# Transformer block with stick-breaking attention, HGRN recurrence, gating and Strassen-Winograd FFN

A Trainium2 kernel in Tile, and a series of changes to it. Each change is traced through the code, then its result is given.

The kernel normalises the input, then interleaves attention heads, recurrent heads and gate projections through Python generators that `run` advances by progress. In the projections and the FFN, fp32 operands are split into a high and a low float32r part, and three matmuls per product accumulate in a PSUM bank. Branch outputs, gates, the residual and the FFN activations go through DRAM tiles between phases, while the FFN uses seven-product Winograd schemes over block quarters. Pools are opened and closed as phases change, so later pools reuse bytes of earlier ones on the left and right sides of SBUF. Tracked accesses to tiles, slots and banks order the engines, and no semaphore is written by hand.

## The inputs

The reference program's inputs, by name, type and shape:

~~~text
x: float32 [1, 1024, 1024]
norm1_g: float32 [1, 1024]
w_in: float32 [1, 1024, 5632]
q_norm_g: float32 [1, 64]
k_norm_g: float32 [1, 64]
lb_table: float32 [2, 512]
hg_norm_g: float32 [1, 128]
w_branch: float32 [1, 1024, 1024]
w_out: float32 [1, 1024, 1024]
norm2_g: float32 [1, 1024]
w_ffn_gate: float32 [1, 1024, 2816]
w_ffn_up: float32 [1, 1024, 2816]
w_ffn_down: float32 [1, 2816, 1024]
~~~

## The kernel

This version passes the check below.

~~~python
from contextlib import ExitStack
import concourse.bass as bass
import concourse.tile as tile
from concourse import mybir
from concourse._compat import with_exitstack
from concourse.masks import make_identity
F32 = mybir.dt.float32
F32R = mybir.dt.float32r
I8 = mybir.dt.int8
U8 = mybir.dt.uint8
AF = mybir.ActivationFunctionType
ALU = mybir.AluOpType
PSUM = bass.MemoryType.PSUM
DRAM = bass.MemoryType.DRAM
P = 128
S = 1024
D = 1024
KT = D // P
HALF = 512
NFT = 22
NP = NFT // 2
EPS = 1e-6
NEG = -float(2.0**100)
LEVELS = [64, 32, 16, 8, 4, 2, 1]
GROUP = 3
ORDER = [1, 6, 2, 5, 7, 4, 3]
NGATE = 10
NT = 9
NA = 8
V_N1, V_N2, V_Q, V_K, V_HG, V_LB = 0, 8, 16, 17, 18, 19
V_W = 27
@with_exitstack
def hybrid_block(ctx: ExitStack, tc, xT, wi, wb, wo, wg, wu, wd, vec, outT):
    nc = tc.nc
    nc.scalar.preload_act_table_set("natural_log_exp_and_others")
    const = ctx.enter_context(tc.tile_pool(name="const", bufs=1))
    wpool = ctx.enter_context(tc.tile_pool(name="wpool", bufs=4))
    psum_st = ExitStack()
    psum = psum_st.enter_context(tc.tile_pool(name="psum", bufs=2, space=PSUM))
    dpool = ctx.enter_context(tc.tile_pool(name="dpool", bufs=1, space=DRAM))
    def bank(tag, bufs):
        return psum.tile([P, 512], F32, tag=tag, bufs=bufs, name=tag)
    def pj():
        return bank("pj", 2)
    def pz():
        return bank("z", 3)
    def pm():
        return bank("ms", 3)
    vt = const.tile([P, V_W], F32, name="vt")
    nc.sync.dma_start(vt, vec)
    def load_w(src, pool=None):
        t = (pool or wpool).tile([P, 1024], F32, tag="w", bufs=2, name="w32")
        nc.sync.dma_start(t, src)
        return t
    def split(src, pool=None, hi_eng="act", tags=("oh", "ol")):
        pool = pool or wpool
        hi = pool.tile([P, 512], F32R, tag=tags[0], name=tags[0])
        lo = pool.tile([P, 512], F32R, tag=tags[1], name=tags[1])
        if hi_eng == "pool":
            nc.gpsimd.tensor_scalar(hi, src, 1.0, 0.0, op0=ALU.mult, op1=ALU.add)
        else:
            nc.scalar.copy(hi, src)
        nc.vector.tensor_tensor(lo, src, hi.bitcast(F32), op=ALU.subtract)
        return hi, lo
    def get_w(src, hi_eng="act"):
        t = load_w(src)
        return [split(t[:, 512 * i:512 * i + 512], hi_eng=hi_eng) for i in range(2)]
    c1 = ExitStack()
    const1 = c1.enter_context(tc.tile_pool(name="const1", bufs=1, side="right"))
    ident = const1.tile([P, P], F32, name="ident")
    ident_r = const1.tile([P, P], F32R, name="ident_r")
    ones_r = const.tile([P, P], F32R, name="ones_r")
    bones_r = const1.tile([P, P], F32R, name="bones_r")
    mask_r = const1.tile([P, P], F32R, name="mask_r")
    eps_t = const.tile([P, 1], F32, name="eps_t")
    one_t = const.tile([P, 1], F32, name="one_t")
    qg = const.tile([P, 1], F32, name="qg")
    lb = const.tile([P, 4], F32, name="lb")
    omlb = const.tile([P, 4], F32, name="omlb")
    nomlb = const.tile([P, 4], F32, name="nomlb")
    lvl_mask = []
    nc.vector.memset(eps_t, EPS)
    nc.vector.memset(one_t, 1.0)
    def setup(sp):
        make_identity(nc, ident)
        nc.vector.tensor_copy(ident_r, ident)
        t2 = sp.tile([P, P], F32, tag="t2", name="t2")
        nc.vector.memset(t2, 0.0)
        nc.vector.memset(t2[0:64, 0:64], 1.0)
        nc.vector.memset(t2[64:128, 64:128], 1.0)
        nc.vector.tensor_copy(bones_r, t2)
        t3 = sp.tile([P, P], F32, tag="t2", name="t3")
        nc.gpsimd.memset(t3, NEG)
        nc.gpsimd.affine_select(
            out=t3, in_=t3, pattern=[[1, P]], compare_op=ALU.is_ge, fill=0.0,
            base=0, channel_multiplier=-1)
        nc.vector.tensor_copy(mask_r, t3)
        for m in LEVELS:
            mk = const1.tile([P, 4, 64 // m, m], I8, name=f"mk{m}")
            nc.gpsimd.memset(mk, 1.0)
            nc.gpsimd.affine_select(
                out=mk, in_=mk, pattern=[[0, 4], [-2 * m, 64 // m], [0, m]],
                compare_op=ALU.is_ge, fill=0.0, base=0, channel_multiplier=1)
            nc.gpsimd.affine_select(
                out=mk, in_=mk, pattern=[[0, 4], [2 * m, 64 // m], [0, m]],
                compare_op=ALU.is_ge, fill=0.0, base=m - 1, channel_multiplier=-1)
            lvl_mask.append(mk.bitcast(U8))
        nc.vector.tensor_scalar(qg, vt[:, V_Q:V_Q + 1], 0.125, None, op0=ALU.mult)
        l0, l1 = vt[:, V_LB:V_LB + 4], vt[:, V_LB + 4:V_LB + 8]
        mx = sp.tile([P, 4], F32, tag="mx", name="mx")
        e0 = sp.tile([P, 4], F32, tag="e0", name="e0")
        e1 = sp.tile([P, 4], F32, tag="e1", name="e1")
        nc.vector.tensor_tensor(mx, l0, l1, op=ALU.max)
        nc.vector.tensor_tensor(e0, l0, mx, op=ALU.subtract)
        nc.vector.tensor_tensor(e1, l1, mx, op=ALU.subtract)
        nc.scalar.activation(e0, e0, AF.Exp)
        nc.scalar.activation(e1, e1, AF.Exp)
        nc.vector.tensor_tensor(e1, e0, e1, op=ALU.add)
        nc.vector.reciprocal(e1, e1)
        nc.vector.tensor_tensor(lb, e0, e1, op=ALU.mult)
        nc.vector.tensor_scalar(omlb, lb, -1.0, 1.0, op0=ALU.mult, op1=ALU.add)
        nc.vector.tensor_scalar(nomlb, omlb, -1.0, None, op0=ALU.mult)
    def hs(h):
        return slice(h * HALF, (h + 1) * HALF)
    def mm3(out, w, kts, a, h, first=True, last=True):
        n = len(kts)
        for i, (kw, ka) in enumerate(kts):
            hi, lo = w[kw // 4]
            ws = slice(kw % 4 * P, (kw % 4 + 1) * P)
            nc.tensor.matmul(out, hi[:, ws], a[ka][0][:, hs(h)], start=first and i == 0, stop=False)
            nc.tensor.matmul(out, hi[:, ws], a[ka][1][:, hs(h)], start=False, stop=False)
            nc.tensor.matmul(out, lo[:, ws], a[ka][0][:, hs(h)], start=False,
                             stop=last and i == n - 1)
    full = [(k, k) for k in range(KT)]
    def rstd_of(dst, ss, n):
        nc.scalar.activation(dst, ss, AF.Ln, bias=eps_t, scale=1.0 / n)
        nc.scalar.activation(dst, dst, AF.Exp, scale=-0.5)
    def a_set(pool):
        return [(pool.tile([P, S], F32R, name=f"ah{k}"), pool.tile([P, S], F32R, name=f"al{k}"))
                for k in range(KT)]
    o_d = [dpool.tile([P, S], F32, name=f"o_d{i}") for i in range(KT)]
    sig_d = [dpool.tile([P, S], F32, name=f"sig_d{i}") for i in range(2 * KT)]
    act_d = [dpool.tile([P, 4 * HALF], F32, name=f"act_d{i}") for i in range(NP)]
    h_d = [dpool.tile([P, S], F32, name=f"h_d{i}") for i in range(KT)]
    xst = ExitStack()
    xn = a_set(xst.enter_context(tc.tile_pool(name="xnp", bufs=1)))
    wfirst = []
    pre = ExitStack()
    pp = pre.enter_context(tc.tile_pool(name="prep", bufs=1))
    pt = pre.enter_context(tc.tile_pool(name="prept", bufs=3))
    ones = pp.tile([P, P], F32, name="ones")
    nc.vector.memset(ones, 1.0)
    nc.vector.tensor_copy(ones_r, ones)
    x32 = [pp.tile([P, S], F32, name=f"x32_{k}") for k in range(KT)]
    for h in range(2):
        for k in range(KT):
            nc.sync.dma_start(x32[k][:, hs(h)], xT[k][:, hs(h)])
        if h == 0:
            raw = [load_w(wi[c]) for c in (0, 4)]
    for h in range(2):
        acc = pt.tile([P, HALF], F32, tag="acc", name="acc")
        for k in range(KT):
            if k == 0:
                nc.scalar.activation(acc, x32[k][:, hs(h)], AF.Square)
            else:
                sq = pt.tile([P, HALF], F32, tag="sq", name="sq")
                nc.scalar.activation(sq, x32[k][:, hs(h)], AF.Square)
                nc.vector.tensor_tensor(acc, acc, sq, op=ALU.add)
        ss = pm()
        nc.tensor.matmul(ss, ones, acc, start=True, stop=True)
        rstd_of(acc, ss, D)
        if h == 0:
            for t in raw:
                wfirst.append([split(t[:, 512 * i:512 * i + 512], hi_eng="pool") for i in range(2)])
        for k in range(KT):
            y = pt.tile([P, HALF], F32, tag="sq", name="y")
            g = vt[:, V_N1 + k:V_N1 + k + 1]
            if k in (2, 5, 7):
                nc.gpsimd.tensor_scalar(y, x32[k][:, hs(h)], g, None, op0=ALU.mult)
                nc.gpsimd.tensor_tensor(y, y, acc, op=ALU.mult)
            else:
                nc.vector.scalar_tensor_tensor(y, x32[k][:, hs(h)], g, acc, op0=ALU.mult,
                                               op1=ALU.mult)
            hi, lo = xn[k]
            nc.scalar.copy(hi[:, hs(h)], y)
            nc.vector.tensor_tensor(lo[:, hs(h)], y, hi[:, hs(h)].bitcast(F32), op=ALU.subtract)
    setup(pp)
    pre.close()
    with ExitStack() as st1:
        stk = st1.enter_context(tc.tile_pool(name="stk", bufs=1, reuse_waits="tile"))
        att = st1.enter_context(tc.tile_pool(name="att", bufs=3, reuse_waits="tile"))
        hgp = st1.enter_context(tc.tile_pool(name="hgp", bufs=1, reuse_waits="tile"))
        def sigmoid_parts(x, tmp, tag):
            a = tmp(tag)
            nc.scalar.activation(a, x, AF.Abs)
            nc.scalar.activation(a, a, AF.Exp, scale=-1.0)
            nc.scalar.activation(a, a, AF.Ln, bias=one_t)
            nc.vector.scalar_tensor_tensor(a, x, 0.0, a, op0=ALU.min, op1=ALU.subtract)
            nc.scalar.activation(a, a, AF.Exp)
            return a
        def proj(col):
            w = get_w(wi[col], "pool")
            for h in range(2):
                ps = pj()
                mm3(ps, w, full, xn, h)
                yield h, ps
        def qk_half(x, g, hi, lo, h):
            sq = att.tile([P, HALF], F32, tag="aa", bufs=NA, name="qsq")
            nc.scalar.activation(sq, x, AF.Square)
            sh = att.tile([P, HALF], F32R, tag="th", bufs=2, name="qsh")
            sl = att.tile([P, HALF], F32R, tag="tl", bufs=2, name="qsl")
            nc.gpsimd.tensor_scalar(sh, sq, 1.0, 0.0, op0=ALU.mult, op1=ALU.add)
            nc.vector.tensor_tensor(sl, sq, sh.bitcast(F32), op=ALU.subtract)
            ss = pm()
            nc.tensor.matmul(ss, bones_r, sh, start=True, stop=False)
            nc.tensor.matmul(ss, bones_r, sl, start=False, stop=True)
            rstd_of(sq, ss, 64)
            nc.vector.scalar_tensor_tensor(x, x, g, sq, op0=ALU.mult, op1=ALU.mult)
            nc.scalar.copy(hi[:, hs(h)], x)
            nc.vector.tensor_tensor(lo[:, hs(h)], x, hi[:, hs(h)].bitcast(F32), op=ALU.subtract)
        def att_in(j, out):
            nat, gain = {}, {"q": qg, "k": vt[:, V_K:V_K + 1]}
            for nm in "qk":
                nat[nm] = (stk.tile([P, S], F32R, tag="h" + nm, name="nat_hi"),
                           stk.tile([P, S], F32R, tag="l" + nm, name="nat_lo"))
            if j == 0:
                order = [(nm, h) for h in range(2) for nm in "qk"]
                ws = dict(zip("qk", wfirst))
            else:
                order = [(nm, h) for nm in "qk" for h in range(2)]
                ws = {}
            for nm, h in order:
                if nm not in ws:
                    ws[nm] = get_w(wi[j if nm == "q" else 4 + j], "pool")
                ps = pj()
                mm3(ps, ws[nm], full, xn, h)
                x = att.tile([P, HALF], F32, tag="aa", bufs=NA, name="qx")
                nc.scalar.copy(x, ps)
                qk_half(x, gain[nm], nat[nm][0], nat[nm][1], h)
                yield
            vx = stk.tile([P, S], F32, tag="vx", name="vx")
            for h, ps in proj(8 + j):
                nc.scalar.copy(vx[:, hs(h)], ps)
                yield
            out["nat"], out["vx"] = nat, vx
        def att_stack(data):
            nat = data["nat"]
            qs = [stk.tile([P, S], F32R, tag=f"qs{e}", name=f"qs{e}") for e in range(2)]
            ks = [[stk.tile([P, S], F32R, tag=f"ks{e}{i}", name=f"ks{e}{i}")
                   for i in range(2)] for e in range(2)]
            for e in range(2):
                for i in range(2):
                    nc.sync.dma_start(qs[e][64 * i:64 * i + 64].bitcast(F32),
                                      nat["q"][i][64 * e:64 * e + 64].bitcast(F32))
                for i in range(2):
                    for d in range(2):
                        nc.sync.dma_start(ks[e][i][64 * d:64 * d + 64].bitcast(F32),
                                          nat["k"][i][64 * e:64 * e + 64].bitcast(F32))
            vx = data["vx"]
            vv = stk.tile([P, 8, 4, 64], F32R, tag="vv", name="vv")
            for h in range(2):
                tp = pm()
                for b in range(4):
                    c = (4 * h + b) * P
                    nc.tensor.transpose(tp[:, b * P:(b + 1) * P], vx[:, c:c + P], ident)
                tv = tp.rearrange("p (b e d) -> p b e d", b=4, e=2)
                nc.scalar.copy(vv[:, 4 * h:4 * h + 4, 0:4:3, :], tv)
                nc.vector.tensor_tensor(
                    vv[:, 4 * h:4 * h + 4, 1:3, :], tv,
                    vv[:, 4 * h:4 * h + 4, 0:4:3, :].bitcast(F32), op=ALU.subtract)
            data["qs"], data["ks"], data["vv"] = qs, ks, vv
        def attention(j, data):
            qs, ks, vv = data["qs"], data["ks"], data["vv"]
            for sb in range(4):
                ot = att.tile([P, 256], F32, tag="ot", bufs=2, name="ot")
                for e in range(2):
                    wt = {}
                    for tb in (2 * sb, 2 * sb + 1):
                        n = (tb + 1) * P
                        spans = [(0, n)] if n <= 512 else [(512, n), (0, 512)]
                        prev = None
                        for c0, c1 in spans:
                            w = c1 - c0
                            z = pz()[:, :w]
                            q = qs[e][:, tb * P:(tb + 1) * P]
                            diag = c1 == n
                            nc.tensor.matmul(z, q, ks[e][0][:, c0:c1], start=True, stop=False)
                            nc.tensor.matmul(z, q, ks[e][1][:, c0:c1], start=False, stop=not diag)
                            if diag:
                                nc.tensor.matmul(z[:, w - P:w], ident_r, mask_r, start=False,
                                                 stop=True)
                            a = att.tile([P, 512], F32, tag="aa", bufs=NA, name="aa")[:, :w]
                            nc.scalar.activation(a, z, AF.Abs)
                            nc.scalar.activation(a, a, AF.Exp, scale=-1.0)
                            nc.scalar.activation(a, a, AF.Ln, bias=one_t)
                            nc.vector.scalar_tensor_tensor(a, z, 0.0, a, op0=ALU.max, op1=ALU.add)
                            c = att.tile([P, 512], F32, tag="aa", bufs=NA, name="cc")[:, :w]
                            nc.vector.tensor_tensor_scan(
                                c[:, ::-1], a[:, ::-1], a[:, ::-1],
                                0.0 if prev is None else prev[:, 0:1],
                                op0=ALU.add, op1=ALU.max)
                            prev = c
                            y = att.tile([P, 512], F32, tag="ww", bufs=5, name="ww")[:, :w]
                            nc.vector.tensor_tensor(y, z, c, op=ALU.subtract)
                            nc.scalar.activation(y, y, AF.Exp)
                            wt[(tb, c0 // 512)] = y
                            yield w / 18432.0
                    pv = pm()[:, :256]
                    for p in range(sb + 1):
                        tp = pm()
                        for bi, b in enumerate((2 * p, 2 * p + 1)):
                            for ti, tb in enumerate((2 * sb, 2 * sb + 1)):
                                if b > tb:
                                    continue
                                off = 256 * bi + (P * ti if b <= 2 * sb else 0)
                                src = wt[(tb, b // 4)]
                                nc.tensor.transpose(tp[:, off:off + P],
                                                    src[:, (b % 4) * P:(b % 4) * P + P], ident)
                        w = 512 if p < sb else 384
                        th = att.tile([P, 512], F32R, tag="th", bufs=2, name="th")
                        tl = att.tile([P, 512], F32R, tag="tl", bufs=2, name="tl")
                        nc.scalar.copy(th[:, :w], tp[:, :w])
                        nc.vector.tensor_tensor(tl[:, :w], tp[:, :w], th[:, :w].bitcast(F32),
                                                op=ALU.subtract)
                        for bi, b in enumerate((2 * p, 2 * p + 1)):
                            ncol = 256 if b <= 2 * sb else P
                            lh = vv[:, b, 2 * e:2 * e + 2, :].rearrange("p a d -> p (a d)")
                            for r in (th, tl):
                                nc.tensor.matmul(
                                    pv[:, 256 - ncol:256], lh, r[:, 256 * bi:256 * bi + ncol],
                                    start=b == 0 and r is th,
                                    stop=b == 2 * sb + 1 and r is tl)
                        yield w / 18432.0
                    tmp = att.tile([P, 256], F32, tag="pvt", bufs=1, name="pvt")
                    own, oth = slice(64 * e, 64 * e + 64), slice(64 - 64 * e, 128 - 64 * e)
                    nc.scalar.copy(tmp[own], pv[oth])
                    nc.vector.tensor_tensor(ot[own], pv[own], tmp[own], op=ALU.add)
                nc.sync.dma_start(o_d[j][:, sb * 256:(sb + 1) * 256], ot)
        def tl(tag, shape=(P, HALF), dt=F32, bufs=1):
            if tuple(shape) == (P, HALF) and tag[0] != "x":
                return hgp.tile(list(shape), dt, tag="t", bufs=NT, name=tag)
            return hgp.tile(list(shape), dt, tag=tag, bufs=bufs, name=tag)
        def hg_in(hd, xs, names):
            for nm in names:
                for h, ps in proj({"q": 12, "f": 16, "i": 20, "g": 24}[nm] + hd):
                    x = tl("x" + nm, bufs=2)
                    nc.scalar.copy(x, ps)
                    xs[nm, h] = x
                    yield
        def hgrn(hd, xs):
            lbs, oml, nom = lb[:, hd:hd + 1], omlb[:, hd:hd + 1], nomlb[:, hd:hd + 1]
            state = None
            step = 1.0 / 28
            for h in range(2):
                sf = sigmoid_parts(xs["f", h], tl, "sf")
                lf = tl("lf")
                nc.scalar.activation(lf, sf, AF.Ln, bias=lbs, scale=oml)
                key = tl("key")
                nc.vector.tensor_scalar(key, sf, nom, oml, op0=ALU.mult, op1=ALU.add)
                bb = tl("bb")
                for c in range(4):
                    cs = slice(c * P, (c + 1) * P)
                    nc.vector.tensor_tensor_scan(bb[:, cs], lf[:, cs], lf[:, cs], 0.0,
                                                 op0=ALU.add, op1=ALU.min)
                yield step
                sq = sigmoid_parts(xs["q", h], tl, "sf")
                q = tl("q")
                nc.vector.tensor_tensor(q, xs["q", h], sq, op=ALU.mult)
                yield step
                qe = tl("qe")
                nc.scalar.activation(qe, bb, AF.Exp)
                nc.vector.tensor_tensor(qe, qe, q, op=ALU.mult)
                b3 = bb.rearrange("p (c t) -> p c t", t=P)
                blast = tl("bl", (P, 4))
                nc.scalar.activation(blast, b3[:, :, P - 1], AF.Exp)
                kd = tl("kd")
                nc.vector.tensor_tensor(kd.rearrange("p (c t) -> p c t", t=P),
                                        b3[:, :, P - 1:P].to_broadcast([P, 4, P]), b3,
                                        op=ALU.subtract)
                nc.scalar.activation(kd, kd, AF.Exp)
                nc.vector.tensor_tensor(kd, kd, key, op=ALU.mult)
                yield step
                vtok, ktok = tl("vtok"), tl("ktok")
                for src, dst in ((xs["i", h], vtok), (kd, ktok)):
                    tp = pm()
                    for c in range(4):
                        nc.tensor.transpose(tp[:, c * P:(c + 1) * P], src[:, c * P:(c + 1) * P],
                                            ident)
                    nc.scalar.copy(dst, tp)
                yield step
                at = tl("at")
                dg = pm()
                for c in range(4):
                    cs = slice(c * P, (c + 1) * P)
                    nc.tensor.matmul(dg[:, cs], key[:, cs], q[:, cs], start=True, stop=True)
                nc.vector.tensor_tensor(
                    at.rearrange("p (c t) -> p c t", t=P), dg.rearrange("p (c t) -> p c t", t=P),
                    ident.rearrange("p (o t) -> p o t", o=1).to_broadcast([P, 4, P]), op=ALU.mult)
                yield step
                for li, m in enumerate(LEVELS):
                    nb = HALF // (2 * m)
                    bv = bb.rearrange("p (n u m) -> p n u m", u=2, m=m)
                    ref = bv[:, :, 0, m - 1:m]
                    dl = tl("dl")
                    dv = dl.rearrange("p (n m) -> p n m", m=2 * m)
                    nc.vector.tensor_tensor(
                        dv, bb.rearrange("p (n m) -> p n m", m=2 * m),
                        ref.to_broadcast([P, nb, 2 * m]), op=ALU.subtract)
                    nc.scalar.activation(dl, dl, AF.Abs)
                    nc.scalar.activation(dl, dl, AF.Exp, scale=-1.0)
                    ql = tl("ql", (P, HALF // 2), bufs=2)
                    nc.vector.tensor_tensor(
                        ql.rearrange("p (n m) -> p n m", m=m),
                        q.rearrange("p (n u m) -> p n u m", u=2, m=m)[:, :, 1, :],
                        dl.rearrange("p (n u m) -> p n u m", u=2, m=m)[:, :, 1, :], op=ALU.mult)
                    nc.vector.tensor_tensor(dl, dl, key, op=ALU.mult)
                    lv = pm()[:, :256]
                    for c in range(4):
                        nc.tensor.matmul(lv[:, c * 64:(c + 1) * 64], dl[:, c * P:(c + 1) * P],
                                         ql[:, c * 64:(c + 1) * 64], start=True, stop=True)
                    nc.vector.copy_predicated(
                        at.rearrange("p (n u m) -> p n u m", u=2, m=m)[:, :, 1, :],
                        lvl_mask[li].rearrange("p c n m -> p (c n) m"),
                        lv.rearrange("p (n m) -> p n m", m=m))
                    yield step
                op = pm()
                for c in range(4):
                    cs = slice(c * P, (c + 1) * P)
                    if state is not None:
                        nc.tensor.matmul(op[:, cs], state, qe[:, cs], start=True, stop=False)
                    nc.tensor.matmul(op[:, cs], vtok[:, cs], at[:, cs], start=state is None,
                                     stop=True)
                    ds_ = pm()[:, :P]
                    nc.tensor.matmul(ds_, ktok[:, cs], vtok[:, cs], start=True, stop=True)
                    new = tl("state", (P, P), bufs=2)
                    if state is None:
                        nc.vector.tensor_copy(new, ds_)
                    else:
                        nc.vector.scalar_tensor_tensor(new, state, blast[:, c:c + 1], ds_,
                                                       op0=ALU.mult, op1=ALU.add)
                    state = new
                yield step
                o = tl("o")
                nc.scalar.copy(o, op)
                sq = tl("osq")
                nc.scalar.activation(sq, o, AF.Square)
                sh, sl = tl("osh", dt=F32R), tl("osl", dt=F32R)
                nc.gpsimd.tensor_scalar(sh, sq, 1.0, 0.0, op0=ALU.mult, op1=ALU.add)
                nc.vector.tensor_tensor(sl, sq, sh.bitcast(F32), op=ALU.subtract)
                ss = pm()
                nc.tensor.matmul(ss, ones_r, sh, start=True, stop=False)
                nc.tensor.matmul(ss, ones_r, sl, start=False, stop=True)
                rstd_of(sq, ss, P)
                nc.vector.scalar_tensor_tensor(o, o, vt[:, V_HG:V_HG + 1], sq, op0=ALU.mult,
                                               op1=ALU.mult)
                sg = sigmoid_parts(xs["g", h], tl, "sg")
                nc.vector.tensor_tensor(sg, sg, xs["g", h], op=ALU.mult)
                nc.vector.tensor_tensor(o, o, sg, op=ALU.mult)
                nc.sync.dma_start(o_d[4 + hd][:, hs(h)], o)
                yield step
        def gate(i, tmp):
            for h, ps in proj(28 + i):
                x = tmp("xf", bufs=2)
                nc.scalar.copy(x, ps)
                s = sigmoid_parts(x, tmp, "sg")
                nc.sync.dma_start(sig_d[i][:, hs(h)], s)
                yield
        def chain(gens, n):
            for g in gens:
                for _ in g:
                    yield 1.0 / n
        def run(gens):
            prog = [0.0] * len(gens)
            live = set(range(len(gens)))
            while live:
                i = min(live, key=lambda k: prog[k])
                try:
                    prog[i] += next(gens[i])
                except StopIteration:
                    live.discard(i)
        pdat = [dict() for _ in range(4)]
        hdat = [dict() for _ in range(4)]
        run([chain([att_in(0, pdat[0]), hg_in(0, hdat[0], "fqi")], 12)])
        for u in range(4):
            att_stack(pdat[u])
            nxt = [hg_in(u, hdat[u], "g")]
            if u < 3:
                nxt += [att_in(u + 1, pdat[u + 1]), hg_in(u + 1, hdat[u + 1], "fqi")]
                n = 14
            else:
                nxt += [gate(i, tl) for i in range(NGATE)]
                n = 2 + 2 * NGATE
            run([attention(u, pdat[u]), hgrn(u, hdat[u]), chain(nxt, n)])
    c1.close()
    st2 = ExitStack()
    op_ = st2.enter_context(tc.tile_pool(name="opool", bufs=1, side="right", reuse_waits="tile"))
    mt = st2.enter_context(tc.tile_pool(name="mt", bufs=2, side="right", reuse_waits="tile"))
    oo = []
    for k in range(KT):
        t = mt.tile([P, S], F32, tag="ld", bufs=2, name="o32")
        nc.sync.dma_start(t, o_d[k])
        hi = op_.tile([P, S], F32R, name=f"oh{k}")
        lo = op_.tile([P, S], F32R, name=f"ol{k}")
        nc.scalar.copy(hi, t)
        nc.vector.tensor_tensor(lo, t, hi.bitcast(F32), op=ALU.subtract)
        oo.append((hi, lo))
    for i in range(NGATE, 2 * KT):
        for _ in gate(i, lambda t, bufs=2: mt.tile([P, HALF], F32, tag=t, bufs=2, name=t)):
            pass
    xst.close()
    mst = ExitStack()
    mx = a_set(mst.enter_context(tc.tile_pool(name="mxp", bufs=1, reuse_waits="tile")))
    for i in range(KT):
        w = get_w(wb[i])
        s0 = mt.tile([P, S], F32, tag="s0", bufs=1, name="s0")
        s1 = mt.tile([P, S], F32, tag="s1", bufs=1, name="s1")
        nc.sync.dma_start(s0, sig_d[i])
        nc.sync.dma_start(s1, sig_d[KT + i])
        for h in range(2):
            y0, y1 = pj(), pz()
            mm3(y0, w, full[:4], oo, h)
            mm3(y1, w, full[4:], oo, h)
            t0 = mt.tile([P, HALF], F32, tag="t0", name="t0")
            t1 = mt.tile([P, HALF], F32, tag="t1", name="t1")
            nc.vector.tensor_tensor(t0, y0, s0[:, hs(h)], op=ALU.mult)
            nc.vector.tensor_tensor(t1, y1, s1[:, hs(h)], op=ALU.mult)
            nc.vector.tensor_tensor(t0, t0, t1, op=ALU.add)
            nc.scalar.copy(mx[i][0][:, hs(h)], t0)
            nc.vector.tensor_tensor(mx[i][1][:, hs(h)], t0, mx[i][0][:, hs(h)].bitcast(F32),
                                    op=ALU.subtract)
    st2.close()
    fst = ExitStack()
    fpool = fst.enter_context(tc.tile_pool(name="fpool", bufs=1, side="right", reuse_waits="tile"))
    fop = {p: [None] * 4 for p in ORDER}
    rr = [fpool.tile([P, HALF], F32, name=f"rr{h}") for h in range(2)]
    def ft(dt, name):
        return fpool.tile([P, HALF], dt, tag="f", bufs=56, name=name)
    def b_ops(blk, make):
        b11, b12, b21, b22 = blk
        make(1, b11)
        make(2, b21)
        make(3, b22)
        nc.vector.tensor_tensor(b22, b22, b12, op=ALU.subtract)
        make(7, b22)
        nc.vector.tensor_tensor(b12, b12, b11, op=ALU.subtract)
        make(5, b12)
        nc.gpsimd.tensor_tensor(b11, b22, b11, op=ALU.add)
        make(6, b11)
        nc.gpsimd.tensor_tensor(b21, b21, b11, op=ALU.subtract)
        make(4, b21)
    with tc.tile_pool(name="wot", bufs=4, reuse_waits="tile") as ot_:
        ss = [pm(), pm()]
        for i in range(4):
            blk = {}
            def tmp(name):
                if i < 3:
                    return ft(F32, name)
                return ot_.tile([P, HALF], F32, tag="x", bufs=7, name=name)
            for e in range(2):
                k = i + 4 * e
                w = get_w(wo[k])
                for h in range(2):
                    xx = tmp("xx")
                    nc.sync.dma_start(xx, xT[k][:, hs(h)])
                    ps = pj()
                    mm3(ps, w, full, mx, h)
                    nc.vector.tensor_tensor(xx, ps, xx, op=ALU.add)
                    nc.sync.dma_start(h_d[k][:, hs(h)], xx)
                    y = tmp("yy")
                    nc.gpsimd.tensor_scalar(y, xx, vt[:, V_N2 + k:V_N2 + k + 1], None,
                                            op0=ALU.mult)
                    blk[e, h] = y
                    sq = tmp("sq")
                    nc.scalar.activation(sq, xx, AF.Square)
                    sh, sl = split(sq)
                    nc.tensor.matmul(ss[h], ones_r, sh, start=i == 0 and e == 0, stop=False)
                    nc.tensor.matmul(ss[h], ones_r, sl, start=False, stop=i == 3 and e == 1)
            def make(p, src):
                hi, lo = ft(F32R, "fh"), ft(F32R, "fl")
                nc.scalar.copy(hi, src)
                nc.vector.tensor_tensor(lo, src, hi.bitcast(F32), op=ALU.subtract)
                fop[p][i] = (hi, lo)
            b_ops((blk[0, 0], blk[0, 1], blk[1, 0], blk[1, 1]), make)
        for h in range(2):
            rstd_of(rr[h], ss[h], D)
    mst.close()
    psum_st.close()
    psum2 = ctx.enter_context(tc.tile_pool(name="psum2", bufs=8, space=PSUM, reuse_waits="tile"))
    def fb():
        return psum2.tile([P, 512], F32, tag="f", name="f")
    def a_ops(pool, a11, a12, a21, a22):
        ops = {1: split(a11, pool)}
        s2 = pool.tile([P, 512], F32, tag="s2", bufs=2, name="s2")
        nc.gpsimd.tensor_tensor(a21, a11, a21, op=ALU.subtract)
        nc.gpsimd.tensor_tensor(s2, a22, a21, op=ALU.subtract)
        ops[6] = split(s2, pool)
        ops[2] = split(a12, pool)
        nc.gpsimd.tensor_tensor(a11, s2, a11, op=ALU.add)
        ops[5] = split(a11, pool)
        ops[7] = split(a21, pool)
        ops[4] = split(a22, pool)
        nc.gpsimd.tensor_tensor(a12, a12, s2, op=ALU.subtract)
        ops[3] = split(a12, pool)
        return ops
    def prod(out, a, bl, start):
        n = len(bl)
        for k in range(n):
            ws = slice(k * P, (k + 1) * P)
            nc.tensor.matmul(out, a[0][:, ws], bl[k][0], start=start and k == 0, stop=False, skip_group_check=True)
            nc.tensor.matmul(out, a[0][:, ws], bl[k][1], start=False, stop=False, skip_group_check=True)
            nc.tensor.matmul(out, a[1][:, ws], bl[k][0], start=False, stop=k == n - 1, skip_group_check=True)
    with ExitStack() as sta:
        wA = sta.enter_context(tc.tile_pool(name="wA", bufs=6, reuse_waits="tile"))
        fa = sta.enter_context(tc.tile_pool(name="fa", bufs=2, reuse_waits="tile"))
        def left(pool, src, p):
            ta, tb = load_w(src[p], pool), load_w(src[p + NP], pool)
            return a_ops(pool, ta[:, :512], ta[:, 512:], tb[:, :512], tb[:, 512:])
        def winograd(a, c):
            x, y, z = fb(), fb(), fb()
            p1 = fa.tile([P, HALF], F32, tag="p1", name="p1")
            prod(x, a[1], fop[1], True)
            nc.scalar.copy(p1, x)
            prod(y, a[6], fop[6], True)
            nc.vector.tensor_tensor(c[:, 1], y, p1, op=ALU.add)
            prod(x, a[2], fop[2], False)
            prod(z, a[5], fop[5], True)
            prod(y, a[7], fop[7], False)
            nc.vector.tensor_tensor(c[:, 3], y, p1, op=ALU.add)
            nc.vector.tensor_tensor(c[:, 3], z, c[:, 3], op=ALU.add)
            prod(y, a[4], fop[4], False)
            nc.vector.tensor_tensor(c[:, 2], y, p1, op=ALU.add)
            prod(z, a[3], fop[3], False)
            nc.vector.tensor_tensor(c[:, 1], z, c[:, 1], op=ALU.add)
            return x
        ag = left(wpool, wg, 0)
        for p in range(NP):
            g = fa.tile([P, 4, HALF], F32, tag="g", bufs=1, name="g")
            au = left(wA, wu, p)
            x = winograd(ag, g)
            nc.vector.tensor_tensor(g[:, 0], x, rr[0], op=ALU.mult)
            for b in range(1, 4):
                nc.gpsimd.tensor_tensor(g[:, b], g[:, b], rr[b % 2], op=ALU.mult)
            for b in range(4):
                nc.scalar.activation(g[:, b], g[:, b], AF.Silu)
            for b in range(4):
                nc.gpsimd.tensor_tensor(g[:, b], g[:, b], rr[b % 2], op=ALU.mult)
            c = fa.tile([P, 4, HALF], F32, tag="c", bufs=1, name="c")
            if p + 1 < NP:
                ag = left(wpool, wg, p + 1)
            x = winograd(au, c)
            nc.vector.tensor_tensor(c[:, 0], x, g[:, 0], op=ALU.mult)
            for b in range(1, 4):
                nc.vector.tensor_tensor(c[:, b], c[:, b], g[:, b], op=ALU.mult)
            nc.sync.dma_start(act_d[p], c.rearrange("p b t -> p (b t)"))
    fst.close()
    wB = ctx.enter_context(tc.tile_pool(name="wB", bufs=3 * GROUP, reuse_waits="tile"))
    fB = ctx.enter_context(tc.tile_pool(name="fB", bufs=1, reuse_waits="tile"))
    hb = [fB.tile([P, S], F32, name=f"hb{k}") for k in range(KT)]
    acc1 = [fB.tile([P, HALF], F32, name=f"acc{d}") for d in range(4)]
    for g0, ps_ in ((0, [0, 1]), (2, [2, 3, 4]), (5, [5, 6, 7]), (8, [8, 9, 10])):
        A, B = {o: {} for o in ORDER}, {o: {} for o in ORDER}
        raw = {}
        for p in ps_:
            ta = wB.tile([P, 1024], F32, tag="w", bufs=2 * GROUP + 2, name="w32")
            tb = wB.tile([P, 1024], F32, tag="w", bufs=2 * GROUP + 2, name="w32")
            nc.sync.dma_start(ta, wd[p])
            nc.sync.dma_start(tb, wd[p + NP])
            c = fB.tile([P, 4, HALF], F32, tag="c", bufs=GROUP + 1, name="c")
            nc.sync.dma_start(c.rearrange("p b t -> p (b t)"), act_d[p])
            raw[p] = (ta, tb, c)
        if g0 == 0:
            for k in range(KT):
                nc.sync.dma_start(hb[k], h_d[k])
        s2 = {}
        for o in ORDER:
            for p in ps_:
                ta, tb, c = raw[p]
                a11, a21, a12, a22 = ta[:, :512], ta[:, 512:], tb[:, :512], tb[:, 512:]
                b11, b12, b21, b22 = (c[:, b] for b in range(4))
                if o == 1:
                    asrc, bsrc = a11, b11
                elif o == 6:
                    s2[p] = wB.tile([P, 512], F32, tag="s2", bufs=GROUP, name="s2")
                    t3 = wB.tile([P, 512], F32, tag="t3", bufs=GROUP, name="t3")
                    nc.gpsimd.tensor_tensor(a21, a11, a21, op=ALU.subtract)
                    nc.gpsimd.tensor_tensor(s2[p], a22, a21, op=ALU.subtract)
                    nc.vector.tensor_tensor(t3, b22, b12, op=ALU.subtract)
                    nc.vector.tensor_tensor(b12, b12, b11, op=ALU.subtract)
                    nc.gpsimd.tensor_tensor(b11, t3, b11, op=ALU.add)
                    raw[p] = (ta, tb, c, t3)
                    asrc, bsrc = s2[p], b11
                elif o == 2:
                    asrc, bsrc = a12, b21
                elif o == 5:
                    nc.gpsimd.tensor_tensor(a11, s2[p], a11, op=ALU.add)
                    asrc, bsrc = a11, b12
                elif o == 7:
                    asrc, bsrc = a21, t3_[p]
                elif o == 4:
                    nc.gpsimd.tensor_tensor(b21, b21, b11, op=ALU.subtract)
                    asrc, bsrc = a22, b21
                else:
                    nc.gpsimd.tensor_tensor(a12, a12, s2[p], op=ALU.subtract)
                    asrc, bsrc = a12, b22
                if o == 6:
                    t3_ = t3_ if p != ps_[0] else {}
                    t3_[p] = t3
                    raw[p] = raw[p][:3]
                A[o][p] = split(asrc, wB, tags=("ah", "al"))
                B[o][p] = split(bsrc, wB, tags=("bh", "bl"))
        last = ps_[-1] == NP - 1
        X, Y, Z = {}, {}, {}
        def step(o, bank, start):
            for d in range(4):
                if start:
                    bank[d] = fb()
                for p in ps_:
                    hi, lo = A[o][p]
                    ws = slice(d * P, (d + 1) * P)
                    bh, bl = B[o][p]
                    nc.tensor.matmul(bank[d], hi[:, ws], bh, start=start and p == ps_[0],
                                     stop=False, skip_group_check=True)
                    nc.tensor.matmul(bank[d], hi[:, ws], bl, start=False, stop=False, skip_group_check=True)
                    nc.tensor.matmul(bank[d], lo[:, ws], bh, start=False,
                                     stop=p == ps_[-1], skip_group_check=True)
        def add(dst, src):
            nc.vector.tensor_tensor(dst, src, dst, op=ALU.add)
        step(1, X, True)
        for d in range(4):
            if g0 == 0:
                nc.vector.tensor_copy(acc1[d], X[d])
            elif not last:
                add(acc1[d], X[d])
            else:
                for k, h in ((d, 1), (d + 4, 0), (d + 4, 1)):
                    add(hb[k][:, hs(h)], X[d])
        step(6, Y, True)
        for d in range(4):
            add(hb[d][:, hs(1)], Y[d])
        step(2, X, False)
        for d in range(4):
            add(hb[d][:, hs(0)], X[d])
            if last:
                nc.sync.dma_start(outT[d][:, hs(0)], hb[d][:, hs(0)])
        step(5, Z, True)
        for d in range(4):
            add(hb[d + 4][:, hs(1)], Z[d])
        step(7, Y, False)
        for d in range(4):
            add(hb[d + 4][:, hs(1)], Y[d])
            if last:
                nc.sync.dma_start(outT[d + 4][:, hs(1)], hb[d + 4][:, hs(1)])
        step(4, Y, False)
        for d in range(4):
            add(hb[d + 4][:, hs(0)], Y[d])
            if last:
                nc.sync.dma_start(outT[d + 4][:, hs(0)], hb[d + 4][:, hs(0)])
        step(3, Z, False)
        for d in range(4):
            add(hb[d][:, hs(1)], Z[d])
            if last:
                nc.sync.dma_start(outT[d][:, hs(1)], hb[d][:, hs(1)])
        if g0 == 5:
            for d in range(4):
                for k, h in ((d, 1), (d + 4, 0), (d + 4, 1)):
                    nc.gpsimd.tensor_tensor(hb[k][:, hs(h)], hb[k][:, hs(h)], acc1[d], op=ALU.add)
def _layout(inputs):
    import numpy as np
    def tiles(w):
        w = np.asarray(w)[0]
        k, n = w.shape
        return np.ascontiguousarray(
            w.reshape(k // P, P, n // P, P).transpose(2, 1, 0, 3)).reshape(n // P, P, k)
    g = {k: np.asarray(v) for k, v in inputs.items()}
    col = lambda v: np.ascontiguousarray(v.reshape(-1, P).T)
    vec = np.concatenate([
        col(g["norm1_g"][0]), col(g["norm2_g"][0]),
        np.concatenate([g["q_norm_g"][0]] * 2)[:, None],
        np.concatenate([g["k_norm_g"][0]] * 2)[:, None],
        g["hg_norm_g"][0][:, None], col(g["lb_table"][0]), col(g["lb_table"][1])], axis=1)
    return {
        "xT": np.ascontiguousarray(g["x"][0].T).reshape(KT, P, S),
        "wi": tiles(g["w_in"]), "wb": tiles(g["w_branch"]), "wo": tiles(g["w_out"]),
        "wg": tiles(g["w_ffn_gate"]), "wu": tiles(g["w_ffn_up"]),
        "wd": np.ascontiguousarray(g["w_ffn_down"][0]).reshape(NFT, P, D),
        "vec": np.ascontiguousarray(vec),
    }
def build(arrays):
    import concourse.bacc as bacc
    nc = bacc.Bacc("TRN2", target_bir_lowering=False, num_devices=1,
                   dynamic_dma_scratch_size=1024)
    args = [nc.dram_tensor(k, v.shape, F32, kind="ExternalInput").ap() for k, v in arrays.items()]
    args.append(nc.dram_tensor("outT", (KT, P, S), F32, kind="ExternalOutput").ap())
    with tile.TileContext(nc) as tc:
        hybrid_block(tc, *args)
    return nc
def kernel(**inputs):
    import numpy as np
    from concourse.bass_utils import run_bass_kernel_spmd
    arrays = _layout(inputs)
    nc = build(arrays)
    r = run_bass_kernel_spmd(nc, [arrays], core_ids=[0])
    out = np.asarray(r.results[0]["outT"]).reshape(D, S)
    return np.ascontiguousarray(out.T).reshape(1, S, D)
~~~

## The check

Each version is built for the chip and then run in the instruction-level simulator with its race detector on. The run must end, and the outputs must be finite and agree with the reference within bounds. A version can fail by a data race (a PSUM bank conflict among them), a semaphore race, a deadlock, NaN or inf, wrong values, a read of memory that it has not written, or a refusal by the build. The simulator fills memory that was never written with NaN and refuses most reads of bytes that still belong to an earlier tile. Tile gives a tile its slot at its first write; tiles of one tag take their slots in the order in which the code first writes them, while other ready work may be reordered; a deadlock over slots is found when the kernel is built.

## Change 1, to the kernel above

~~~diff
--- before.py
+++ after.py
@@ -493,8 +493,8 @@
             run([attention(u, pdat[u]), hgrn(u, hdat[u]), chain(nxt, n)])
     c1.close()
     st2 = ExitStack()
-    op_ = st2.enter_context(tc.tile_pool(name="opool", bufs=1, side="right", reuse_waits="tile"))
-    mt = st2.enter_context(tc.tile_pool(name="mt", bufs=2, side="right", reuse_waits="tile"))
+    op_ = st2.enter_context(tc.tile_pool(name="opool", bufs=1, side="right"))
+    mt = st2.enter_context(tc.tile_pool(name="mt", bufs=2, side="right"))
     oo = []
     for k in range(KT):
         t = mt.tile([P, S], F32, tag="ld", bufs=2, name="o32")
@@ -530,7 +530,7 @@
                                     op=ALU.subtract)
     st2.close()
     fst = ExitStack()
-    fpool = fst.enter_context(tc.tile_pool(name="fpool", bufs=1, side="right", reuse_waits="tile"))
+    fpool = fst.enter_context(tc.tile_pool(name="fpool", bufs=1, side="right"))
     fop = {p: [None] * 4 for p in ORDER}
     rr = [fpool.tile([P, HALF], F32, name=f"rr{h}") for h in range(2)]
     def ft(dt, name):
~~~

The change drops `reuse_waits="tile"` from the pools `opool`, `mt` and `fpool`, leaving them on the default way of waiting for reused space. Two things are to be checked: whether first writes into `opool` and `mt` still come after the last accesses to the `const1` bytes they reuse, and whether `fpool`'s waits on `opool` and `mt` can all be met in the order the scheduler issues work.

`const1` holds `ident`, `ident_r`, `bones_r` and `mask_r` at 512 bytes per partition and seven `mk` tiles at 256, 3.75 KiB in all. Their readers after `setup`, the transposes, the mask and `bones_r` matmuls, the `at` product and `copy_predicated`, are all issued inside `with ExitStack() as st1:`, ahead of `c1.close()`. A tile is released only after all of its accessors, and a first write into reused bytes waits for that. By its name, the dropped argument divides this wait by tile; without it, the wait may cover more tiles. The pools open in that phase nearly fill the partition, so the 96 KiB of `opool` and `mt` also reach bytes of `hgp`, `att` and `stk`, whose accesses are issued inside the same block. None of these accesses needs anything from `opool` or `mt`, so the wait is met.

`opool` (16 tiles, 64 KiB) and `mt` (32 KiB) are last accessed in the loop over `wb[i]`. `fpool` is first written by `nc.sync.dma_start(xx, xT[k][:, hs(h)])`, after `st2.close()`. The `wb` loop draws on two `w`, four `oh` and four `ol` slots, two `pj` and three `z` banks. Claims on one tag follow code order, so the `wo` loop's claims come after them. Even a wait on every tile of `opool`, `mt` and the closed `st1` pools points only at earlier code, and no circle forms.

Verdict: it passes the check.

Result: the version passed the check.

## Change 2, to the kernel above

~~~diff
--- before.py
+++ after.py
@@ -729,11 +729,12 @@
         for d in range(4):
             if g0 == 0:
                 nc.vector.tensor_copy(acc1[d], X[d])
-            elif not last:
+            else:
                 add(acc1[d], X[d])
-            else:
+        if last:
+            for d in range(4):
                 for k, h in ((d, 1), (d + 4, 0), (d + 4, 1)):
-                    add(hb[k][:, hs(h)], X[d])
+                    nc.gpsimd.tensor_tensor(hb[k][:, hs(h)], hb[k][:, hs(h)], acc1[d], op=ALU.add)
         step(6, Y, True)
         for d in range(4):
             add(hb[d][:, hs(1)], Y[d])
@@ -760,10 +761,6 @@
             add(hb[d][:, hs(1)], Z[d])
             if last:
                 nc.sync.dma_start(outT[d][:, hs(1)], hb[d][:, hs(1)])
-        if g0 == 5:
-            for d in range(4):
-                for k, h in ((d, 1), (d + 4, 0), (d + 4, 1)):
-                    nc.gpsimd.tensor_tensor(hb[k][:, hs(h)], hb[k][:, hs(h)], acc1[d], op=ALU.add)
 def _layout(inputs):
     import numpy as np
     def tiles(w):
~~~

The change adds the last group's `X[d]` into `acc1[d]` and adds `acc1` to three `hb` quarters once, after the last group's `step(1, X, True)`, instead of after group `g0 == 5`. Two things are to be checked: whether `acc1[d]` then holds each group's first product exactly once, and whether the `nc.gpsimd` adds into `hb` land before the `outT` transfers read those quarters.

The group loop runs four times, with 2, 3, 3 and 3 indices in `ps_`, covering 0 to 10. Each time `step(1, X, True)` starts four banks, and `acc1[d]` takes `X[d]`: by `tensor_copy` for `g0 == 0`, by `add` for 2, 5 and 8. `step(2, X, False)` then writes the same banks, and that write must follow the read. So `acc1[d]` collects four first products, each once, without the second product. The add of `acc1` into `hb` stands under `if last:`, true only for the group ending at index 10.

The twelve `nc.gpsimd` adds touch `acc1[d]` and `hb`, both in SBUF; the Trainium skill's page "PSUM — Partial Sum Buffer" bars GpSimd from PSUM. Their quarters are `(d, 1)`, `(d + 4, 0)` and `(d + 4, 1)`. Later vector adds read and rewrite these quarters after `step(3, Z, False)`, `step(4, Y, False)` and `step(7, Y, False)`, and each `outT` transfer reads what its add wrote. The quarter `(d, 0)`, sent after `step(2, X, False)`, takes the first product from `X[d]` directly.

Verdict: it passes the check.

Result: the version passed the check.

## Change 3, to the kernel above

~~~diff
--- before.py
+++ after.py
@@ -69,6 +69,7 @@
     const1 = c1.enter_context(tc.tile_pool(name="const1", bufs=1, side="right"))
     ident = const1.tile([P, P], F32, name="ident")
     ident_r = const1.tile([P, P], F32R, name="ident_r")
+    nc.vector.tensor_copy(ident_r, ident)
     ones_r = const.tile([P, P], F32R, name="ones_r")
     bones_r = const1.tile([P, P], F32R, name="bones_r")
     mask_r = const1.tile([P, P], F32R, name="mask_r")
@@ -81,9 +82,13 @@
     lvl_mask = []
     nc.vector.memset(eps_t, EPS)
     nc.vector.memset(one_t, 1.0)
-    def setup(sp):
+    ones = const1.tile([P, P], F32, name="ones")
+    nc.vector.memset(ones, 1.0)
+    nc.vector.tensor_copy(ones_r, ones)
+    def setup():
         make_identity(nc, ident)
         nc.vector.tensor_copy(ident_r, ident)
+        sp = c1.enter_context(tc.tile_pool(name="setup", bufs=1, side="right"))
         t2 = sp.tile([P, P], F32, tag="t2", name="t2")
         nc.vector.memset(t2, 0.0)
         nc.vector.memset(t2[0:64, 0:64], 1.0)
@@ -184,8 +189,8 @@
             hi, lo = xn[k]
             nc.scalar.copy(hi[:, hs(h)], y)
             nc.vector.tensor_tensor(lo[:, hs(h)], y, hi[:, hs(h)].bitcast(F32), op=ALU.subtract)
-    setup(pp)
     pre.close()
+    setup()
     with ExitStack() as st1:
         stk = st1.enter_context(tc.tile_pool(name="stk", bufs=1, reuse_waits="tile"))
         att = st1.enter_context(tc.tile_pool(name="att", bufs=3, reuse_waits="tile"))
~~~

The change adds an early copy of `ident` into `ident_r`, writes a `ones` tile from `const1`, and runs `setup` after `pre.close()` with its own right-side pool. Two things are to be checked: whether the `setup` pool and the `mk` tiles that `const1` gains after it opens occupy separate live bytes, and whether `ident` is written before each `tensor_copy` that reads it.

`const1` now holds five tiles of 512 bytes per partition, `ones` included, and seven `mk` tiles of 256 bytes: 4.25 KiB. The `setup` pool has its own slots, `t2` at 512 bytes and `mx`, `e0`, `e1` padded to 32 each, 608 bytes beside it. The two do not share bytes. In `setup`, `make_identity` precedes its copy, but the early `tensor_copy` reads an unwritten `ident`. That second fault shows only when instructions execute; pools are placed before that, in the build.

`sp` is entered on `c1`, so it stays open until `c1.close()`, beside all pools of `st1`. Open together, in KiB per partition, are `const` 0.81, `wpool` 28, `xnp` 64, `const1` 4.25, `setup` 0.59, `stk` 52 and `att` 37. `hgp` adds nine `t` slots (18), eight `x` slots (16), `ql` 2, `state` 1 and 32 bytes for `bl`. The sum is 223.69 KiB. The Trainium skill's page "SBUF — State Buffer" gives 224 KiB, and `dynamic_dma_scratch_size=1024` takes 1 KiB of it. `hgp`, entered last, does not fit.

Verdict: the build refuses it.

Result: the version was refused by the build.

~~~text
ValueError: Not enough space for pool "hgp" with 37.03125 kb per partition, max_allocated=0 in MemoryType.SB. There was 36.1875 kb per partition left
  Pool allocated at kernel.py:197
  line 806, in kernel: nc = build(arrays)
  line 800, in build: hybrid_block(tc, *args)
~~~
